# Final down-projection of the dense FFN in layer 0: residual kept in ACC, splits and squares per whole channel row, new square buffers, later PLE weight load

A Trainium2 kernel in raw Bass, reviewed for correctness before it was run.

## The reference

~~~python
import jax
import jax.numpy as jnp
from jax import lax
import numpy as np
D_MODEL = 1024
BATCH = 1
SEQ = 1024
DEPTH = 2
DEC_BATCH = 8
DEC_SEQ = 8
PAST_LEN = 8192
PAGE_SIZE = 128
N_BRANCH = 4
D_BRANCH = D_MODEL // N_BRANCH
N_GROUPS = 4
GROUP_DIM = D_BRANCH // N_GROUPS
CONV_A_W = 3
CONV_B_W = 31
POOL_WINDOWS = (2, 4, 8, 16)
POOL_MAX = 16
CHUNK = 128
D_PLE = 256
D_FF = 2816
N_EXPERTS = 8
TOP_K = 2
D_FF_EXPERT = 3584
N_DENSE = (DEPTH + 1) // 2
N_MOE = DEPTH // 2
EPS = 1e-6
OFF_A_H = 0
OFF_A_B = OFF_A_H + D_BRANCH
OFF_A_C = OFF_A_B + D_BRANCH
OFF_CF_A = OFF_A_C + D_BRANCH
OFF_CF_B = OFF_CF_A + D_BRANCH
OFF_POOL = OFF_CF_B + D_BRANCH
OFF_U = OFF_POOL + D_BRANCH
OFF_V = OFF_U + D_BRANCH
OFF_GATE = OFF_V + D_BRANCH
IN_COLS = OFF_GATE + N_BRANCH * D_MODEL
kernel_name = 'gated_conv_pool_sgu_hybrid_step'
def _rmsnorm(x, g):
    xf = x.astype(jnp.float32)
    y = xf * lax.rsqrt(jnp.mean(xf * xf, axis=-1, keepdims=True) + EPS)
    return (y * g.astype(jnp.float32)).astype(x.dtype)
def _layernorm(x, g, b):
    xf = x.astype(jnp.float32)
    xc = xf - jnp.mean(xf, axis=-1, keepdims=True)
    var = jnp.mean(xc * xc, axis=-1, keepdims=True)
    y = xc * lax.rsqrt(var + EPS) * g.astype(jnp.float32) + b.astype(jnp.float32)
    return y.astype(x.dtype)
def _cols(z, off):
    return z[..., off:off + D_BRANCH]
def _causal_depthwise_conv(x, buf, w):
    width, ch = w.shape
    xp = jnp.concatenate([buf.astype(x.dtype), x], axis=1)
    y = lax.conv_general_dilated(xp, w.astype(x.dtype)[:, None, :], window_strides=(1,), padding='VALID',
                                 dimension_numbers=('NWC', 'WIO', 'NWC'), feature_group_count=ch)
    return y, xp[:, xp.shape[1] - (width - 1):]
def _multiscale_pool(z, buf, pos0, w_pool, scale):
    n, seq, _ = z.shape
    zp = jnp.concatenate([buf.astype(z.dtype), z], axis=1)
    zf = zp.astype(jnp.float32).reshape(n, seq + POOL_MAX - 1, N_GROUPS, GROUP_DIM)
    cs = jnp.concatenate([jnp.zeros_like(zf[:, :1]), jnp.cumsum(zf, axis=1)], axis=1)
    top = cs[:, POOL_MAX:]
    pos = pos0 + jnp.arange(seq)
    means = []
    for g, w in enumerate(POOL_WINDOWS):
        s = top[:, :, g] - cs[:, POOL_MAX - w:POOL_MAX - w + seq, g]
        cnt = jnp.minimum(w, pos + 1).astype(jnp.float32)[None, :, None]
        means.append(s / cnt)
    pooled = jnp.stack(means, axis=2) - zf[:, POOL_MAX - 1:]
    y = jnp.einsum('blgc,gcd->blgd', pooled.astype(z.dtype), w_pool).reshape(n, seq, D_BRANCH)
    return y * scale, zp[:, zp.shape[1] - (POOL_MAX - 1):]
def _chunk_sgu(u, v, ws, bs):
    n, seq, _ = v.shape
    n_chunks = -(-seq // CHUNK)
    pad = n_chunks * CHUNK - seq
    vp = jnp.pad(v, ((0, 0), (0, pad), (0, 0))).reshape(n, n_chunks, CHUNK, N_GROUPS, GROUP_DIM)
    mask = jnp.tril(jnp.ones((CHUNK, CHUNK), dtype=bool))
    wm = jnp.where(mask, ws, 0).astype(v.dtype)
    s = jnp.einsum('gts,bnsgc->bntgc', wm, vp) + bs.T[:, :, None].astype(v.dtype)
    s = s.reshape(n, n_chunks * CHUNK, D_BRANCH)[:, :seq]
    last = ((seq - 1) // CHUNK) * CHUNK
    return u * s, v[:, last:]
def _swiglu(x, wg, wu, wd):
    h = jax.nn.silu(jnp.einsum('bld,df->blf', x, wg)) * jnp.einsum('bld,df->blf', x, wu)
    return jnp.einsum('blf,fd->bld', h, wd)
def _moe_swiglu(x, w_router, wg, wu, wd):
    shp = x.shape
    xt = x.reshape(-1, D_MODEL)
    logits = jnp.dot(xt.astype(jnp.float32), w_router.astype(jnp.float32))
    top_v, top_i = lax.top_k(logits, TOP_K)
    top_w = jax.nn.softmax(top_v, axis=-1)
    flat_e = top_i.reshape(-1)
    order = jnp.argsort(flat_e)
    tok = order // TOP_K
    xs = xt[tok]
    sizes = jnp.bincount(flat_e, length=N_EXPERTS).astype(jnp.int32)
    h = jax.nn.silu(lax.ragged_dot(xs, wg, sizes)) * lax.ragged_dot(xs, wu, sizes)
    ys = lax.ragged_dot(h, wd, sizes) * top_w.reshape(-1)[order][:, None].astype(x.dtype)
    y = jnp.zeros_like(xt).at[tok].add(ys)
    return y.reshape(shp)
def _trunk(x, p, buf_a, buf_b, buf_pool, pos0, W):
    n, seq, _ = x.shape
    if buf_a is None:
        buf_a = jnp.zeros((DEPTH, n, CONV_A_W - 1, D_BRANCH), x.dtype)
        buf_b = jnp.zeros((DEPTH, n, CONV_B_W - 1, D_BRANCH), x.dtype)
        buf_pool = jnp.zeros((DEPTH, n, POOL_MAX - 1, D_BRANCH), x.dtype)
    new_a, new_b, new_pool, new_v = [], [], [], []
    for i in range(DEPTH):
        xn = _rmsnorm(x, W['norm_mix_g'][i])
        z = jnp.einsum('bld,dk->blk', xn, W['w_in'][i])
        za = _cols(z, OFF_A_C) * _cols(z, OFF_A_H)
        ya, st_a = _causal_depthwise_conv(za, buf_a[i], W['conv_a_w'][i])
        br_a = _cols(z, OFF_A_B) * ya
        glu = _cols(z, OFF_CF_A) * jax.nn.sigmoid(_cols(z, OFF_CF_B))
        yb, st_b = _causal_depthwise_conv(glu, buf_b[i], W['conv_b_w'][i])
        br_b = jax.nn.silu(_layernorm(yb + W['conv_b_bias'][i], W['conv_b_ln_g'][i], W['conv_b_ln_b'][i]))
        br_c, st_p = _multiscale_pool(_cols(z, OFF_POOL), buf_pool[i], pos0, W['pool_w'][i], W['pool_scale'][i])
        v = _layernorm(_cols(z, OFF_V), W['sgu_ln_g'][i], W['sgu_ln_b'][i])
        br_d, st_v = _chunk_sgu(_cols(z, OFF_U), v, W['sgu_w'][i], W['sgu_b'][i])
        branches = jnp.stack([br_a, br_b, br_c, br_d], axis=2)
        proj = jnp.einsum('blic,icd->blid', branches, W['w_branch'][i])
        gates = jax.nn.sigmoid(z[..., OFF_GATE:].reshape(n, seq, N_BRANCH, D_MODEL))
        mixed = jnp.sum(gates * proj, axis=2)
        x = x + jnp.einsum('bld,de->ble', mixed, W['w_out'][i])
        xn = _rmsnorm(x, W['norm_ffn_g'][i])
        j = i // 2
        if i % 2 == 0:
            f = _swiglu(xn, W['ffn_w_gate'][j], W['ffn_w_up'][j], W['ffn_w_down'][j])
        else:
            f = _moe_swiglu(xn, W['router_w'][j], W['moe_w_gate'][j], W['moe_w_up'][j], W['moe_w_down'][j])
        x = x + f
        g = jax.nn.sigmoid(jnp.einsum('bld,de->ble', _rmsnorm(x, W['norm_ple_g'][i]), W['ple_w_gate'][i]))
        x = x + g * jnp.einsum('blp,pd->bld', p[i], W['ple_w_proj'][i])
        new_a.append(st_a)
        new_b.append(st_b)
        new_pool.append(st_p)
        new_v.append(st_v)
    y = _rmsnorm(x, W['final_norm_g'])
    return y, jnp.stack(new_a), jnp.stack(new_b), jnp.stack(new_pool), jnp.stack(new_v)
def setup_inputs(seed: int = 0) -> dict:
    key = jax.random.key(seed)
    ks = iter(jax.random.split(key, 48))
    def nrm(shape, scale=1.0):
        return jax.random.normal(next(ks), shape, jnp.float32) * scale
    def gain(shape):
        return 1.0 + 0.05 * nrm(shape)
    return {
        'x_prompt': nrm((BATCH, SEQ, D_MODEL)),
        'x_sample': nrm((DEC_BATCH, DEC_SEQ, D_MODEL)),
        'state_conv_a': nrm((DEPTH, DEC_BATCH, CONV_A_W - 1, D_BRANCH)),
        'state_conv_b': nrm((DEPTH, DEC_BATCH, CONV_B_W - 1, D_BRANCH)),
        'state_pool': nrm((DEPTH, DEC_BATCH, POOL_MAX - 1, D_BRANCH)),
        'p_prompt': nrm((DEPTH, BATCH, SEQ, D_PLE)),
        'p_sample': nrm((DEPTH, DEC_BATCH, DEC_SEQ, D_PLE)),
        'norm_mix_g': gain((DEPTH, D_MODEL)),
        'w_in': nrm((DEPTH, D_MODEL, IN_COLS), D_MODEL ** -0.5),
        'conv_a_w': nrm((DEPTH, CONV_A_W, D_BRANCH), CONV_A_W ** -0.5),
        'conv_b_w': nrm((DEPTH, CONV_B_W, D_BRANCH), CONV_B_W ** -0.5),
        'conv_b_bias': nrm((DEPTH, D_BRANCH), 0.02),
        'conv_b_ln_g': gain((DEPTH, D_BRANCH)),
        'conv_b_ln_b': nrm((DEPTH, D_BRANCH), 0.02),
        'pool_w': nrm((DEPTH, N_GROUPS, GROUP_DIM, GROUP_DIM), GROUP_DIM ** -0.5),
        'pool_scale': gain((DEPTH, D_BRANCH)),
        'sgu_ln_g': gain((DEPTH, D_BRANCH)),
        'sgu_ln_b': nrm((DEPTH, D_BRANCH), 0.02),
        'sgu_w': nrm((DEPTH, N_GROUPS, CHUNK, CHUNK), CHUNK ** -0.5),
        'sgu_b': gain((DEPTH, N_GROUPS, CHUNK)),
        'w_branch': nrm((DEPTH, N_BRANCH, D_BRANCH, D_MODEL), D_BRANCH ** -0.5),
        'w_out': nrm((DEPTH, D_MODEL, D_MODEL), D_MODEL ** -0.5),
        'norm_ffn_g': gain((DEPTH, D_MODEL)),
        'ffn_w_gate': nrm((N_DENSE, D_MODEL, D_FF), D_MODEL ** -0.5),
        'ffn_w_up': nrm((N_DENSE, D_MODEL, D_FF), D_MODEL ** -0.5),
        'ffn_w_down': nrm((N_DENSE, D_FF, D_MODEL), D_FF ** -0.5),
        'router_w': nrm((N_MOE, D_MODEL, N_EXPERTS), D_MODEL ** -0.5),
        'moe_w_gate': nrm((N_MOE, N_EXPERTS, D_MODEL, D_FF_EXPERT), D_MODEL ** -0.5),
        'moe_w_up': nrm((N_MOE, N_EXPERTS, D_MODEL, D_FF_EXPERT), D_MODEL ** -0.5),
        'moe_w_down': nrm((N_MOE, N_EXPERTS, D_FF_EXPERT, D_MODEL), D_FF_EXPERT ** -0.5),
        'norm_ple_g': gain((DEPTH, D_MODEL)),
        'ple_w_gate': nrm((DEPTH, D_MODEL, D_MODEL), D_MODEL ** -0.5),
        'ple_w_proj': nrm((DEPTH, D_PLE, D_MODEL), D_PLE ** -0.5),
        'final_norm_g': gain((D_MODEL,)),
    }
def reference(x_prompt, x_sample, state_conv_a, state_conv_b, state_pool, p_prompt, p_sample,
              norm_mix_g, w_in, conv_a_w, conv_b_w, conv_b_bias, conv_b_ln_g, conv_b_ln_b,
              pool_w, pool_scale, sgu_ln_g, sgu_ln_b, sgu_w, sgu_b, w_branch, w_out,
              norm_ffn_g, ffn_w_gate, ffn_w_up, ffn_w_down, router_w, moe_w_gate, moe_w_up, moe_w_down,
              norm_ple_g, ple_w_gate, ple_w_proj, final_norm_g):
    W = {
        'norm_mix_g': norm_mix_g, 'w_in': w_in, 'conv_a_w': conv_a_w, 'conv_b_w': conv_b_w,
        'conv_b_bias': conv_b_bias, 'conv_b_ln_g': conv_b_ln_g, 'conv_b_ln_b': conv_b_ln_b,
        'pool_w': pool_w, 'pool_scale': pool_scale, 'sgu_ln_g': sgu_ln_g, 'sgu_ln_b': sgu_ln_b,
        'sgu_w': sgu_w, 'sgu_b': sgu_b, 'w_branch': w_branch, 'w_out': w_out,
        'norm_ffn_g': norm_ffn_g, 'ffn_w_gate': ffn_w_gate, 'ffn_w_up': ffn_w_up, 'ffn_w_down': ffn_w_down,
        'router_w': router_w, 'moe_w_gate': moe_w_gate, 'moe_w_up': moe_w_up, 'moe_w_down': moe_w_down,
        'norm_ple_g': norm_ple_g, 'ple_w_gate': ple_w_gate, 'ple_w_proj': ple_w_proj,
        'final_norm_g': final_norm_g,
    }
    y_prompt, a_p, b_p, pool_p, v_p = _trunk(x_prompt, p_prompt, None, None, None, 0, W)
    y_sample, a_s, b_s, pool_s, v_s = _trunk(x_sample, p_sample, state_conv_a, state_conv_b, state_pool,
                                             PAST_LEN, W)
    return (y_prompt, y_sample, a_p, b_p, pool_p, v_p, a_s, b_s, pool_s, v_s)
_drawn_inputs = setup_inputs
def setup_inputs(seed=0):
    import zlib
    import numpy as np
    out = dict(_drawn_inputs(seed))
    spreads = {}
    factors = {'conv_b_bias': 2.92, 'conv_b_ln_b': 4.911, 'sgu_ln_b': 2.915, 'norm_ple_g': 3.63}
    for name, (base, spread) in spreads.items():
        noise = np.random.default_rng([zlib.crc32(name.encode()), seed]).standard_normal(out[name].shape)
        drawn = base * np.exp(spread * noise) if base else spread * noise
        out[name] = jnp.asarray(drawn.astype(out[name].dtype))
    for name, factor in factors.items():
        out[name] = (out[name] * factor).astype(out[name].dtype)
    return out
~~~

## The kernel before

This version passed the check below.

Parts that the change does not touch are left out, as marked.

~~~python
from contextlib import ExitStack, contextmanager
import concourse.bass as bass
from concourse import mybir
F32 = mybir.dt.float32
F32R = mybir.dt.float32r
I32 = mybir.dt.int32
U32 = mybir.dt.uint32
ALU = mybir.AluOpType
ACT = mybir.ActivationFunctionType
AXX = mybir.AxisListType.X
P = 128
D = 1024
KC = D // P
DEPTH = 2
SEQ = 1024
NSEQ, DSEQ = 8, 8
NTOK = SEQ + NSEQ * DSEQ
NT = -(-NTOK // P)
DB = 256
DFF = 2816
NE = 8
DFE = 3584
EPS = 1e-6
BLOCKS = ((0, 384), (384, 384), (768, 320))
GROUPS = 4
WINDOWS = (2, 4, 8, 16)
POOL_MAX = max(WINDOWS)
OFF_H, OFF_AB, OFF_AC, OFF_CFA, OFF_CFB, OFF_POOL, OFF_U, OFF_V, OFF_GATE = (DB * i for i in range(9))
BR_A, BR_B, BR_C, BR_D = range(4)
CAP = 336
EXTRA = -(-NTOK // CAP) - 1
PAIRS = 2 * NTOK
SLOTS = NE + PAIRS // CAP
FFN_GROUPS = DFF // 256
MOE_GROUPS = DFE // 256
XBLK = ((0, 128), (128, 128), (256, CAP - 256))
SIZES = tuple(range(232, CAP + 1, 8))
LIST = SLOTS + 2
L_EXPERT, L_ROW, L_SIZE, L_NUM = (LIST * i for i in range(4))
RAW, HL, BANKS, LOOK = 2, 4, 6, 3
OUTS = 6
GATHERS = 3
LEAF = 99
# ... lines 44 to 92 left out
def build(nc, A, O):
    es = ExitStack()
    sem = lambda name: es.enter_context(nc.semaphore(name))
# ... lines 96 to 107 left out
    XHI = sb("XHI", [P, KC, NTOK], F32R)
    XLO = sb("XLO", [P, KC, NTOK], F32R)
    WRAW = [sb(f"WRAW{i}", [P, 2048]) for i in range(RAW)]
    WHI_RING = sb("WHI", [P, HL, KC, P], F32R)
    WLO_RING = sb("WLO", [P, HL, KC, P], F32R)
    WHI = [WHI_RING[:, i] for i in range(HL)]
    WLO = [WLO_RING[:, i] for i in range(HL)]
    RSTD = sb("RSTD", [P, NTOK])
    T = [sb(f"T{i}", [P, 384]) for i in range(4)]
    IDF = sb("IDF", [P, P])
    IDR = sb("IDR", [P, P], F32R)
    TRIL = sb("TRIL", [P, P])
    ONES = sb("ONES", [P, P])
    PAR = sb("PAR", [P, 4 * 38 + 7 * KC])
    RTOK = sb("RTOK", [P, NT])
    EPSC = sb("EPSC", [P, 1])
    WIN = sb("WIN", [P, 2])
    WINV = sb("WINV", [P, 2])
    FIXT = sb("FIXT", [P, 2, 16])
    PH = place[0]
    END = nc.sbuf_usable_end
    XHF, XLF = XHI[:].bitcast(F32), XLO[:].bitcast(F32)
    MIXED = at("MIXED", [P, KC, NTOK], F32, PH)
    MLO = at("MLO", [P, KC, NTOK], F32R, PH)
    MHI = at("MHI", [P, KC, NTOK], F32R, PH + 34816)
# ... lines 133 to 144 left out
    V, SWRAW, BDRAW, WT, BD, BIAS, LNG, LNB, ST, PRS, NRS, BNS, MV, VR = sub.values()
    PA, PB, PC = 2, 30, 15
    WA, WB, WC = (p + SEQ + NSEQ * (p + DSEQ) for p in (PA, PB, PC))
    AR1 = PH + 34816
    GLU = at("GLU", [P, 2, WB], F32, AR1)
    SQB = at("SQB", [P, 2, NTOK], F32, AR1)
    up = lambda size: -(-size // 32) * 32
    YB = at("YB", [P, 2, NTOK], F32, AR1 + up(2 * WB * 4))
    AR2 = AR1 + up(2 * WB * 4) + 2 * NTOK * 4
    UB = at("UB", [P, 2, NTOK], F32, AR2)
    ZA = at("ZA", [P, 2, WA], F32, AR2)
    YA = at("YA", [P, 2, NTOK], F32, AR2 + up(2 * WA * 4))
    ZP = at("ZP", [P, 2, WC], F32, AR2)
    YP = at("YP", [P, 2, NTOK], F32, AR2 + up(2 * WC * 4))
    KEEP = at("KEEP", [P, 272], F32, PH + 72896)
    assert AR2 + up(2 * WC * 4) + 2 * NTOK * 4 <= PH + 72896
    XIN = at("XIN", [P, NT, D], F32, PH + 32768)
    SQS = at("SQS", [P, NTOK], F32, PH + 69632)
    PWR = [at(f"PWR{i}", [P, 2, P], F32, PH + 73984 + 1024 * i) for i in range(2)]
    PWL = [at(f"PWL{i}", [P, 2, P], F32R, PH + 73984 + 1024 * i) for i in range(2)]
    PWH = [at(f"PWH{i}", [P, 2, P], F32R, PH + 76032 + 1024 * i) for i in range(2)]
    halves_at = lambda name, low, high: tuple(at(name + x, [P, 2, NTOK], F32R, off) for x, off in (("HI", high), ("LO", low)))
    U_SPLIT = halves_at("U", AR2, AR2 + 2 * NTOK * 4)
    YA_SPLIT = halves_at("YA", AR2 + up(2 * WA * 4), AR2)
    YB_SPLIT = halves_at("YB", AR1 + up(2 * WB * 4), AR1)
    YP_SPLIT = halves_at("YP", AR2 + up(2 * WC * 4), AR2)
    assert AR2 + 4 * NTOK * 4 <= PH + 72896
    OUTST = at("OUTST", [120, DB], F32, PH + 78080)
    PBD = at("PBD", [P, 2, P], F32, PH + 78080 + 1024)
    assert PH + 78080 + 2048 <= END, (PH, END)
    ACC = at("ACC", [P, KC, NTOK], F32, PH)
    HHI = [at(f"HHI{i}", [P, 2, NTOK], F32R, PH + 34816 + 17408 * i) for i in range(2)]
    HLO = [at(f"HLO{i}", [P, 2, NTOK], F32R, PH + 34816 + 17408 * i + 8704) for i in range(2)]
    GS = at("GS", [P, 2, NTOK], F32, PH + 69632)
    XNEW = at("XNEW", [P, KC, NTOK], F32, PH)
    PTOK = at("PTOK", [P, NT, DB], F32, PH + 52224)
    PT = at("PT", [P, 2, NTOK], F32, PH + 34816)
    P_SPLIT = [halves_at("PT", PH + 34816, PH + 43520), halves_at("PTM", PH + 37888, PH + 46592)]
    PTS = [PT, at("PTM", [P, 2, NTOK], F32, PH + 37888)]
    PTILE = [at(f"PTILE{j}", [P, DB], F32, off) for j, off in enumerate(
        [names["RSTD"] + 1024 * i for i in range(4)] + [names["T2"] + 1024 * i for i in range(3)] + [PH + 78080, PH + 79104])]
    YOUT = [at(f"YOUT{i}", [P, D], F32, PH + 34816 + 4096 * i) for i in range(OUTS)]
    o = [PH]
    def mo(name, shape, dt=F32):
        size = 4
        for s in shape[1:]:
            size *= s
# ... lines 192 to 194 left out
    XG = mo("XG", [P, 3, D])
    XSH = mo("XSH", [P, KC, CAP], F32R)
    XSL = mo("XSL", [P, KC, CAP], F32R)
    EHI = [mo(f"EHI{i}", [P, 2, CAP], F32R) for i in range(2)]
    ELO = [mo(f"ELO{i}", [P, 2, CAP], F32R) for i in range(2)]
    EG = mo("EG", [P, 2, CAP])
    EACC = mo("EACC", [P, KC, CAP])
    YT = [mo(f"YT{i}", [P, D]) for i in range(2)]
    YT.append(at("YT2", [P, D], F32, PH + 69632))
    LG = mo("LG", [P, NT, NE])
    MX = mo("MX", [P, NT, NE])
    IX = mo("IX", [P, NT, NE], U32)
    IXF = mo("IXF", [P, NT, NE])
    OH = [mo(f"OH{i}", [P, NT, NE]) for i in range(2)]
    SS = mo("SS", [P, NT, NE])
    CS = mo("CS", [P, NT, NE])
    TM = mo("TM", [P, NT, NE])
    POSF = mo("POSF", [P, 2, NT])
    POSI = mo("POSI", [P, 2, NT], I32)
    TW = mo("TW", [P, 2, NT])
    CNT = mo("CNT", [P, NE])
    BASE = at("BASE", [P, NE], F32, PH + 80000)
    ITEMS = mo("ITEMS", [1, 4 * LIST], I32)
    assert o[0] <= PH + 69632, o[0] - PH
    NJ = NE * (EXTRA + 1)
    lo = PH + 73984 + 4096
    XF = [at(f"XF{i}", [P, KC, P], F32, PH + 4096 * i) for i in range(7)]
    LGT = at("LGT", [2 * NE, NTOK], F32, PH + 28672)
    MASK = at("MASK", [P, CAP], F32, lo)
    IDT = at("IDT", [P, NT, 4], I32, PH + 80128)
    LPICK = at("LPICK", [SLOTS, 3, NJ], F32, PH + 33024)
    LSEL = at("LSEL", [SLOTS, NJ], F32, PH + 33408)
    LDIAG = at("LDIAG", [SLOTS, 3, SLOTS], F32, PH + 33536)
    assert 28672 + 4 * NTOK <= 33024 and 12 * SLOTS <= 256 and 4 * NJ <= 128
    IDX = at("IDX", [P, len(XBLK), 4], I32, PH + 80288)
    SCRAP = at("SCRAP", [P, 1], F32, PH + 80352)
    assert PH + 80356 <= END
    o = [PH + 73984]
    RWS = mo("RWS", [P, KC, 2 * NE], F32R)
    RW = mo("RW", [P, KC, NE])
    IOT = mo("IOT", [P, NE])
    RANKS = mo("RANKS", [P, CAP])
    TRIS = mo("TRIS", [P, P])
    TWIN = mo("TWIN", [2 * NE, NE])
    C0 = mo("C0", [P, NT])
    IDS = mo("IDS", [P, len(XBLK)], I32)
    CAPS = mo("CAPS", [P, EXTRA])
    LEVEL = mo("LEVEL", [SLOTS, len(SIZES) - 1])
    SLI = mo("SLI", [SLOTS, 1])
    DESC = mo("DESC", [P, NE])
    FIRST = mo("FIRST", [P, NE])
    KEY = mo("KEY", [P, 4])
    FIRST_EXPERT = mo("FIRST_EXPERT", [1, 1], I32)
    LROW = mo("LROW", [SLOTS, 6, NJ])
    LOUT = mo("LOUT", [SLOTS, 4])
    assert o[0] <= lo
    LCMP = at("LCMP", [SLOTS, NJ, len(SIZES) - 1], F32, lo)
    ROWT = [at(f"ROWT{i}", [P, D], F32, off) for i, off in enumerate(
        [PH + 33792 + 4096 * i for i in range(3)] + [PH + 47232 + 4096 * i for i in range(4)] + [PH + 69632, names["RSTD"]])]
    YG = [[at(f"YG{i}{k}", [P, D], F32, PH + 8192 * i + 4096 * k) for k in range(2)] for i in range(GATHERS)]
    DG = at("DG", [P, 2, NT, P], F32, PH + 24576)
    TC = [at(f"TC{i}", [P, KC, P], F32, off) for i, off in enumerate((PH + 33792, PH + 57984))]
    assert 8192 * GATHERS <= 24576 and NT <= 9
    assert lo + 1920 <= PH + 80000 <= END - 4 * NE
    XR = nc.dram_tensor("token_rows", [NTOK, D], F32).ap()
    XS = nc.dram_tensor("sorted_tokens", [PAIRS + CAP, 4], I32).ap()
    YS = nc.dram_tensor("expert_rows", [PAIRS + CAP, D], F32).ap()
    PS = es.enter_context(nc.psum_tensor("PS", [P, 8, 512], F32))
    S = {n: sem(n) for n in (
# ... lines 264 to 274 left out
    T_MOE = 24 + 4 + len(ffn_l) + 4 + 24 + 4
    T_PLE = 24 + 4 + len(ffn_l)
# ... lines 277 to 279 left out
    R_CB, R_CA, R_BIAS, R_LG, R_LB, R_PS = 0, 31, 34, 35, 36, 37
# ... lines 281 to 284 left out
    def pieces(j, buf, pad):
# ... lines 286 to 290 left out
        if t0 + n > SEQ:
            s = buf[:, pad + SEQ:].rearrange("p (s t) -> p s t", s=NSEQ)[:, :, pad:]
            out.append((SEQ - t0, n - (SEQ - t0), s))
        return out
    def shaped(ap, like):
# ... lines 296 to 298 left out
    def groups(n):
        yield ("GU", 0)
        for g in range(1, n):
            yield ("GU", g)
            yield ("DN", g - 1)
        yield ("DN", n - 1)
    FFN_LOOP, MOE_LOOP = (FFN_GROUPS - 3) // 2, (MOE_GROUPS - 4) // 2
    assert FFN_GROUPS % 2 == 1 and MOE_GROUPS % 2 == 0
    Q_FFN = 3 * KC + 6 + 12 + 48 + 18 + 48 + 6 + 48 + 48 + 24
    Q_LAST_DOWN = Q_FFN + 12 + 36 * (FFN_GROUPS - 1)
    W_FFN = 3 * KC + KC + 3 * KC
    W_LAST_DOWN = W_FFN + 6 * FFN_GROUPS
    W_MIX1 = W_FFN + 6 * FFN_GROUPS + 3 * KC + 3 * KC
    MERGE_EARLY = (AR2 - (PH + 34816)) // (NTOK * 4)
    W_MOE = W_MIX1 + 3 * KC + KC + 3 * KC
    Q_MIX1 = Q_LAST_DOWN + 24 + 48 + 6 + 12 + 48 + 18 + 48 + 6 + 48 + 48
    def ffn_schedule(n, loops):
        steps = list(groups(n))
        return steps[:1], steps[1:5], steps[1 + 4 * loops:]
    def spacer(eng):
        eng.sem_inc(S["spacer"], 1)
    def load_p(q, tiles, l):
        for j in range(NT):
            n = tokens(j)
            src = A["p_prompt"][l, 0, j * P:(j + 1) * P, :] if j < NT - 1 else A["p_sample"][l].rearrange("s t d -> (s t) d")
# ... lines 324 to 326 left out
    def _(sp):
# ... lines 328 to 350 left out
        for l in range(DEPTH):
            w_in = A["w_in"][l]
            def gate_project(br):
                for j in range(4):
                    load(cols(w_in, OFF_GATE + br * D + j * DB))
# ... lines 356 to 389 left out
            else:
# ... lines 391 to 393 left out
                NF = DFE // P
# ... lines 395 to 432 left out
    def _(g):
# ... lines 434 to 482 left out
        for _ in range(24 + 4 - 2):
            fold()
        fold(), fold()
        with g.Fori(0, FFN_LOOP) as i:
            st = looped([tile], i, {tile: 6})
            for _ in range(6):
                fold()
        leave([tile], st, {tile: 6}, FFN_LOOP)
        kp[0] = tile.n
        while tile.n < 24 + 4 + len(ffn_l):
            fold()
        fold(), fold()
        for d in range(KC):
            for j, (t0, n) in enumerate(BLOCKS):
                w = W_LAST_DOWN + 3 * d + j
                g.wait_ge(S["split_hi"], w + 1)
                square, total = T[2 + w % 2][:, 0:n], SQS[:, t0:t0 + n]
                if d:
                    if j == 0:
                        g.wait_ge(S["squares_added"], 3 * d)
                    g.tensor_tensor(total, total, square, ALU.add).then_inc(S["squares_added"], 1)
                else:
                    g.tensor_copy(total, square).then_inc(S["squares_added"], 1)
        for _ in range(2):
            fold()
        fold(), fold()
        layer_params(1)
        for _ in range(24 + 4 - 2):
            fold()
        g.wait_ge(S["evicted"], Q_MIX1)
        g.dma_start(RW[:], A["router_w"][0].rearrange("(k p) e -> p k e", p=P)).then_inc(S["rw_loaded"], 16)
        for dst, pattern, base in ((IOT[:], [[1, NE]], 0), (RANKS[:], [[1, CAP]], 0), (CAPS[:], [[CAP, EXTRA]], CAP),
                                   (LEVEL[:], [[SIZES[1] - SIZES[0], len(SIZES) - 1]], SIZES[0]), (DESC[:], [[-1, NE]], 2 * NE),
                                   (LROW[:, 0, 0:NE * EXTRA], [[1, NE], [0, EXTRA]], 0), (LROW[:, 0, NE * EXTRA:NJ], [[1, NE]], 0)):
            g.iota(dst, pattern=pattern, base=base, channel_multiplier=0, allow_small_or_imprecise_dtypes=True).then_inc(S["consts"], 1)
# ... lines 518 to 520 left out
        g.wait_ge(S["ids_ready"], 1)
        for c, (r0, n) in enumerate(XBLK):
            g.indirect_dma_start(XG[0:n, c, :], None, XR[0:NTOK, :], bass.IndirectOffsetOnAxis(ap=IDS[0:n, c:c + 1], axis=0)).then_inc(S["xg_ready"], 16)
        g.wait_ge(S["pool_own"], 3)
        for j, (r0, n) in enumerate(XBLK):
            g.dma_start(XS[PAIRS + r0:PAIRS + r0 + n, :], IDT[0:n, j, :]).then_inc(S["scattered"], 16)
        g.wait_ge(S["places_ready"], 1)
# ... lines 528 to 537 left out
        with g.Fori(0, SLOTS) as it:
            with g.If(it < n_items):
# ... lines 540 to 542 left out
                for j, (r0, n) in enumerate(XBLK):
                    g.dma_start(IDX[0:n, j, :], XS[bass.ds(row + r0, n), :]).then_inc(S["idx_ready"], 16)
                g.wait_ge(S["idx_ready"], it * 48 + 48)
                spacer(g)
# ... lines 547 to 565 left out
    def _(pe):
# ... lines 567 to 573 left out
        def misc_bank():
# ... lines 575 to 577 left out
            return 6 + m.n % 2
        def product(bank, n, slot, hi, lo, splits=None):
            for k in range(KC):
                if splits is not None:
                    pe.wait_ge(S["split_done"], splits(k))
                wh, wl = WHI[slot][:, k, :], WLO[slot][:, k, :]
                pe.matmul(PS[:, bank, 0:n], wh, hi(k), start=(k == 0), stop=False)
                pe.matmul(PS[:, bank, 0:n], wh, lo(k), start=False, stop=False)
                ins = pe.matmul(PS[:, bank, 0:n], wl, hi(k), start=False, stop=(k == KC - 1))
            return ins
        def blocks_of(HI, LO, splits=None, between=()):
            slot = unit.n % HL
            for j, (t0, n) in enumerate(BLOCKS):
                b = open_bank()
                product(b, n, slot, lambda k: HI[:, k, t0:t0 + n], lambda k: LO[:, k, t0:t0 + n],
                        (lambda k: splits(j, k)) if splits else None).then_inc(q.next(), 1)
                if j < len(between):
                    between[j]()
        def column_unit(HI, LO, splits=None, between=()):
            use()
            blocks_of(HI, LO, splits, between)
# ... lines 599 to 613 left out
        sq, diag = Count(), Count()
        def gate_project(ready, count, Y, splits=None, between=()):
            def branch(t0, n):
                b = open_bank()
# ... lines 618 to 623 left out
            for d in range(KC):
# ... lines 625 to 632 left out
                else:
                    for t0, n in BLOCKS:
                        b = open_bank()
                        product(b, n, slot, lambda k: XHI[:, k, t0:t0 + n], lambda k: XLO[:, k, t0:t0 + n]).then_inc(q.next(), 1)
                        if t0 == 0:
                            pe.wait_ge(S["pw_lo"], pw.n + 1)
# ... lines 639 to 702 left out
        for l in range(DEPTH):
# ... lines 704 to 715 left out
            else:
                use()
                slot = unit.n % HL
                for j, (t0, n) in enumerate(BLOCKS):
                    pe.wait_ge(S["evicted"], KC * (j + 1))
                    b = open_bank()
                    product(b, n, slot, lambda k: XHI[:, k, t0:t0 + n], lambda k: XLO[:, k, t0:t0 + n]).then_inc(q.next(), 1)
                unit.n += 1
                column_unit(XHI, XLO, between=(spread,))
# ... lines 725 to 821 left out
            else:
# ... lines 823 to 906 left out
                last = MOE_GROUPS - 1
                def gate_up(rows, splits=None):
                    use()
                    b = open_bank()
                    product(b, rows, unit.n % HL, lambda k: XSH[:, k, 0:rows], lambda k: XSL[:, k, 0:rows], splits).then_inc(q.next(), 1)
                    unit.n += 1
                def add_down(rows, g, after=lambda d: None):
# ... lines 914 to 1082 left out
                for j in range(NT):
                    n = tokens(j)
                    pe.wait_ge(S[f"gathered{j % GATHERS}"], 32 * (j // GATHERS + 1))
                    for h in range(2):
                        b = open_bank()
                        dst = PS[:, b, 0:4 * P].rearrange("p (k t) -> p k t", k=4)[:, :, 0:n]
                        pe.matmul(dst, IDR[:], XHI[:, 4 * h:4 * h + 4, j * P:j * P + n], start=True, stop=False)
                        pe.matmul(dst, IDR[:], XLO[:, 4 * h:4 * h + 4, j * P:j * P + n], start=False, stop=False)
                        for k in range(4):
                            c0 = (4 * h + k) * P
                            for e in range(2):
                                ins = pe.matmul(PS[:, b, k * P:k * P + n], YG[j % GATHERS][e][0:n, c0:c0 + P], DG[0:n, e, j, 0:n], start=False,
                                                stop=(k == 3 and e == 1))
                        ins.then_inc(q.next(), 1)
                    if j:
                        sum_squares(j - 1)
                sum_squares(NT - 1).then_inc(m.next(), 1)
            if l == 0:
                last_down = W_FFN + 6 * FFN_GROUPS
                gate_project("p_ready", 1, P_SPLIT[0], splits=lambda j, k: last_down + 3 * k + j + 1,
                             between=(lambda: (p_columns([PTOK[:, i, :] for i in range(NT)]), stats()), spread))
            else:
                gate_project("p_ready", 2, P_SPLIT[1], splits=lambda j, k: hs.at(hs.n + min(6 * j + 6, 2 * NT)), between=(spread,))
        stats()
        pe.wait_ge(S["xnew_ready"], 3 * KC)
        for j in range(NT):
            n = tokens(j)
            for h in range(2):
                b = misc_bank() if h else open_bank()
                spacer(pe)
                for k in range(4):
                    ins = pe.transpose(PS[0:n, b, k * P:(k + 1) * P], XNEW[:, 4 * h + k, j * P:j * P + n], IDF[:])
                ins.then_inc((m if h else q).next(), 1)
    @block.scalar
    def _(act):
        halves, q, m = Count(S["hi_ready"]), Count(), Count()
        fold, req, split = Count(), Count(S["act_done"]), Count(S["split_hi"])
        scaled = Count(S["act_scaled"])
        kp = [0, kinds]
        def convert(misc=False):
# ... lines 1123 to 1126 left out
            if norm is not None and here:
                if half == 0:
# ... lines 1129 to 1131 left out
                    for k in range(KC):
                        act.activation(w[:, k, :], w[:, k, :], ACT.Copy, scale=gain(norm)[:, k:k + 1]).then_inc(scaled.next(), 1)
                    act.wait_ge(scaled.sem, scaled.at(scaled.n))
            elif norm is not None:
# ... lines 1136 to 1142 left out
            elif q.n:
                act.wait_ge(S["mm_done"], q.at(q.n))
            act.activation(WHI[halves.n % HL][:], raw_view(tile % RAW, half, kind), ACT.Copy).then_inc(halves.next(), 1)
        def serve(f):
            act.wait_ge(S["act_req"], req.at(req.n + 1))
            f().then_inc(req.next(), 1)
        def split_x(src, dst, n, added=None):
            act.wait_ge(S["split_req"], split.at(split.n + 1))
            act.activation(dst, src, ACT.Copy)
            if added is not None and added > 0:
                act.wait_ge(S["squares_added"], added)
            act.activation(T[2 + split.n % 2][:, 0:n], src, ACT.Square).then_inc(split.next(), 1)
        def norm_sqrt(count=D):
            serve(lambda: act.activation(RTOK[:], RTOK[:], ACT.Sqrt, bias=EPSC[:], scale=1.0 / count))
        def load_pw(w, u):
            if q.n:
                act.wait_ge(S["mm_done"], q.at(q.n))
# ... lines 1160 to 1164 left out
        def split_pw():
            act.wait_ge(S[f"pw_ready{pw.n % 2}"], 16 * (pw.n // 2 + 1))
            act.activation(PWH[pw.n % 2][:], PWR[pw.n % 2][:], ACT.Copy).then_inc(S["pw_hi"], 1)
            pw.n += 1
        pw_loads, pw = Count(), Count()
# ... lines 1170 to 1205 left out
        for t0, n in BLOCKS:
            for c in range(KC):
                act.wait_ge(S["mm_done"], q.n + 1)
                act.activation(XHI[:, c, t0:t0 + n], PS[:, q.n % BANKS, 0:n], ACT.Copy).then_inc(split.next(), 1)
                q.n += 1
        m.n += 2
# ... lines 1212 to 1214 left out
        for block, (t0, n) in enumerate(BLOCKS):
            tiles = range(t0 // P, -(-(t0 + n) // P))
            act.wait_ge(S[f"x_loaded{block}"], 16 * len(tiles))
            for j in tiles:
                w = tokens(j)
                act.activation(XIN[0:w, j, :], XIN[0:w, j, :], ACT.Square, accum_out=RTOK[0:w, j:j + 1]).then_inc(S["row_squares"], 1)
        convert()
        load_pw(A["w_branch"][0, BR_D], 0)
        for l in range(DEPTH):
# ... lines 1224 to 1269 left out
            def merge_high(d):
                act.wait_ge(S["split_req"], split.at(split.n + 1))
                act.activation(MHI[:, d, :], MIXED[:, d, :], ACT.Copy).then_inc(split.next(), 1)
            sigmoid_steps(wb[BR_C], None, after=lambda d: merge_high(d) if d < MERGE_EARLY else None)
            act.wait_ge(S["mm_done"], q.at(q.n))
# ... lines 1275 to 1284 left out
            if l == 0:
                m.n += 3
                def step(kind, g, last=False):
                    if kind == "GU":
                        for f in range(2):
                            convert()
                            q.n += 3
                            for t0, n in BLOCKS:
                                serve(lambda: act.activation(GS[:, f, t0:t0 + n], GS[:, f, t0:t0 + n], ACT.Silu))
                        for f in range(2):
                            convert()
                            q.n += 3
                            for t0, n in BLOCKS:
                                act.wait_ge(S["split_req"], split.at(split.n + 1))
                                act.activation(HHI[g % 2][:, f, t0:t0 + n], T[split.n % 2][:, 0:n], ACT.Copy).then_inc(split.next(), 1)
                    else:
                        convert()
                        if last:
                            load_pw(A["ple_w_proj"][0], 0)
                            for d in range(KC):
                                for j, (t0, n) in enumerate(BLOCKS):
                                    split_x(T[split.n % 2][:, 0:n], XHI[:, d, t0:t0 + n], n, added=3 * d + j - 1)
                        q.n += 24
                        convert()
                head, body, tail = ffn_schedule(FFN_GROUPS, FFN_LOOP)
                for s in head:
                    step(*s)
                cs = [halves, q, fold, req, split]
                per = {halves: 12, q: 72, fold: 4, req: 12, split: 12}
                with act.Fori(0, FFN_LOOP) as i:
                    st = looped(cs, i, per)
                    for s in body:
                        step(*s)
                leave(cs, st, per, FFN_LOOP)
# ... lines 1319 to 1321 left out
            else:
                act.wait_ge(S["scale_ready"], 1)
                for j in range(NT):
                    n = tokens(j)
                    for h in range(2):
                        act.wait_ge(S["mm_done"], q.n + 1)
                        src = PS[0:n, q.n % BANKS, :]
                        act.activation(ROWT[j][0:n, h * 512:h * 512 + 512], src, ACT.Copy, scale=RTOK[0:n, j:j + 1]).then_inc(S["evicted"], 1)
                        q.n += 1
                    act.wait_ge(S["evicted"], q.n)
# ... lines 1332 to 1345 left out
                def prepare(k):
                    act.wait_ge(S["misc_done"], m.at(m.n + 1))
                    act.sem_inc(S["spacer"], 1)
                    act.activation(XSH[:, k, :], PS[:, 6 + m.n % 2, 0:CAP], ACT.Copy, scale=gain(3)[:, k:k + 1]).then_inc(split.next(), 1)
                    m.n += 1
                def item_out(number, row):
                    act.wait_ge(S["ys_out"], number * 48)
                    for j, (r0, n) in enumerate(XBLK):
                        act.wait_ge(S["ys_full"], number * 3 + (j + 1))
                        act.dma_start(YS[bass.ds(row + r0, n), :], YT[j][0:n, :]).then_inc(S["ys_out"], 16)
                def step(kind, g, conv, between=lambda: None):
                    if kind == "GU":
# ... lines 1358 to 1361 left out
                        for f in range(2):
                            conv()
                            q.n += 1
                            act.wait_ge(S["split_req"], split.at(split.n + 1))
                            act.activation(EHI[g % 2][:, f, :], T[split.n % 2][:, 0:CAP], ACT.Copy).then_inc(split.next(), 1)
                    else:
                        conv()
# ... lines 1369 to 1423 left out
                for j in range(NT):
                    n = tokens(j)
                    for h in range(2):
                        act.wait_ge(S["mm_done"], q.at(q.n + 1))
                        act.sem_inc(S["spacer"], 1)
                        src = PS[:, q.n % BANKS, 0:4 * P].rearrange("p (k t) -> p k t", k=4)[:, :, 0:n]
                        act.activation(XHI[:, 4 * h:4 * h + 4, j * P:j * P + n], src, ACT.Copy).then_inc(split.next(), 1)
                        if j > 1 and h == 0:
                            act.wait_ge(S["sums_taken"], j - 1)
                        act.activation(TC[j % 2][:, 4 * h:4 * h + 4, 0:n], src, ACT.Square).then_inc(S["squared"], 1)
                        q.n += 1
                m.n += 1
# ... lines 1436 to 1441 left out
            for d in range(KC):
# ... lines 1443 to 1449 left out
                def squares(t0, n):
                    act.wait_ge(S["split_req"], split.at(split.n + 1))
                    x = XNEW[:, d, t0:t0 + n]
                    act.activation(T[2 + split.n % 2][:, 0:n], x, ACT.Square).then_inc(split.next(), 1)
                    if l == 1:
                        act.wait_ge(S["split_hi"], split.at(split.n))
                        act.sem_inc(S["spacer"], 1)
                        act.activation(x, x, ACT.Copy, scale=gain(6)[:, d:d + 1]).then_inc(S["xnew_ready"], 1)
                for j, (t0, n) in enumerate(BLOCKS):
                    if j == 2 and d < KC - 1:
# ... lines 1460 to 1464 left out
                    if last:
                        for k in range(KC):
                            act.wait_ge(S["split_req"], split.at(split.n + 1))
                            act.activation(XHI[:, k, t0:t0 + n], XNEW[:, k, t0:t0 + n], ACT.Copy).then_inc(split.next(), 1)
                if d == 0:
                    for t0, n in BLOCKS:
# ... lines 1471 to 1476 left out
        for j in range(NT):
# ... lines 1478 to 1481 left out
            act.sem_inc(S["spacer"], 1)
            act.activation(YOUT[j % OUTS][0:n, 512:D], PS[0:n, 6 + m.n % 2, :], ACT.Copy, scale=RTOK[0:n, j:j + 1]).then_inc(S["misc_free"], 1)
            m.n += 1
            act.wait_ge(S["misc_free"], m.at(m.n))
# ... lines 1486 to 1494 left out
    def _(dve):
# ... lines 1496 to 1512 left out
        pending = []
        def finish_x():
            if not pending:
                return
            d, j, src, n_req, low, add = pending.pop()
            t0, n = BLOCKS[j]
            dve.wait_ge(S["split_hi"], sreq.at(n_req))
            if low:
                v.do(dve.tensor_tensor(XLO[:, d, t0:t0 + n], src, XHF[:, d, t0:t0 + n], ALU.subtract), None if add else split)
# ... lines 1522 to 1529 left out
            v.sync()
        def split_x(d, j, src, low=True, add=True):
            dve.sem_inc(sreq.next(), 1)
            finish_x()
# ... lines 1534 to 1590 left out
        def merge_low(d):
            dve.wait_ge(S["split_hi"], split.at(split.n + 1))
            v.do(dve.tensor_tensor(MLO[:, d, :], MIXED[:, d, :], MHI[:, d, :].bitcast(F32), ALU.subtract), split)
        def gates(d, j, pulls=0):
# ... lines 1595 to 1601 left out
            return t[:, 0:n], req.n
        def gate_project(br_first, br_pulls, merge=False):
            def add_branch(d, j, t, served):
                t0, n = BLOCKS[j]
# ... lines 1606 to 1697 left out
        for j, (t0, n) in enumerate(BLOCKS):
            for c in range(KC):
                ps = main_ready()
                dve.wait_ge(S["split_hi"], sreq.n + 1)
                sreq.n += 1
                v.do(dve.tensor_tensor(XLO[:, c, t0:t0 + n], ps[:, 0:n], XHF[:, c, t0:t0 + n], ALU.subtract), q)
# ... lines 1704 to 1712 left out
        for l in range(DEPTH):
# ... lines 1714 to 1954 left out
            if l == 0:
# ... lines 1956 to 1959 left out
                def step(kind, g, last=False):
                    if kind == "GU":
                        for f in range(2):
                            convert()
                            for t0, n in BLOCKS:
                                ps = main_ready()
                                v.do(dve.tensor_tensor(GS[:, f, t0:t0 + n], ps[:, 0:n], RSTD[:, t0:t0 + n], ALU.mult), q)
                                v.sync()
                                dve.sem_inc(req.next(), 1)
                        for f in range(2):
                            convert()
                            for j, (t0, n) in enumerate(BLOCKS):
                                ps = main_ready()
                                t = T[sreq.n % 2][:, 0:n]
                                if f == 0 and j == 0:
                                    dve.wait_ge(S["act_done"], req.at(req.n))
                                v.do(dve.tensor_tensor(t, ps[:, 0:n], RSTD[:, t0:t0 + n], ALU.mult), q)
                                v.sync()
                                v.do(dve.tensor_tensor(t, t, GS[:, f, t0:t0 + n], ALU.mult))
                                v.sync()
                                dve.sem_inc(sreq.next(), 1)
                                dve.wait_ge(S["split_hi"], sreq.at(sreq.n))
                                v.do(dve.tensor_tensor(HLO[g % 2][:, f, t0:t0 + n], t, HHI[g % 2][:, f, t0:t0 + n].bitcast(F32), ALU.subtract), split)
                                v.sync()
                    else:
                        convert()
                        for d in range(KC):
                            for j, (t0, n) in enumerate(BLOCKS):
                                ps = main_ready()
                                if last:
                                    t = T[sreq.n % 2][:, 0:n]
                                    v.do(dve.tensor_tensor(t, ps[:, 0:n], ACC[:, d, t0:t0 + n], ALU.add), q)
                                    v.sync()
                                    split_x(d, j, t, add=False)
                                else:
                                    a = ACC[:, d, t0:t0 + n]
                                    v.do(dve.tensor_tensor(a, ps[:, 0:n], a, ALU.add), q)
                        finish_x()
                        v.sync()
                        convert()
                head, body, tail = ffn_schedule(FFN_GROUPS, FFN_LOOP)
                for s in head:
                    step(*s)
                cs = [conv, q, req, split, sreq, v.own]
                per = {conv: 12, q: 72, req: 12, split: 12, sreq: 12, v.own: 12}
                with dve.Fori(0, FFN_LOOP) as i:
                    st = looped(cs, i, per)
                    for s in body:
                        step(*s)
                leave(cs, st, per, FFN_LOOP)
                kp[0] += 12 * (FFN_LOOP - 1)
                for s in tail:
                    step(*s, last=(s == tail[-1]))
                dve.wait_ge(S["squares_added"], 3 * KC)
                dve.sem_inc(sqc.next(), 1)
            else:
                formed = Count(S["xf_ready"])
                def row_sums(j):
                    t = slice(j * P, j * P + tokens(j))
                    v.do(dve.tensor_tensor(XF[j][:, :, 0:tokens(j)], XHF[:, :, t], XLF[:, :, t], ALU.add), formed)
                row_sums(0)
                for j, (t0, n) in enumerate(BLOCKS):
                    if j:
                        row_sums(j)
                    if j == 2:
                        row_sums(3)
# ... lines 2026 to 2115 left out
                EXPERT, ROW, SIZE, ACTIVE, PLACE, OTHER = range(6)
# ... lines 2117 to 2180 left out
                def prepare(k):
                    dve.wait_ge(S["split_hi"], split.at(split.n + 1))
                    spacer(dve)
                    v.do(dve.scalar_tensor_tensor(XSL[:, k, :], PS[:, 6 + m.n % 2, 0:CAP], gain(3)[:, k:k + 1], XSH[:, k, :].bitcast(F32),
# ... lines 2185 to 2200 left out
                def step(kind, g, between=lambda d: None):
                    if kind == "GU":
# ... lines 2203 to 2209 left out
                        for f in range(2):
# ... lines 2211 to 2217 left out
                            convert()
                            dve.wait_ge(S["split_hi"], sreq.at(sreq.n))
                            v.do(dve.tensor_tensor(ELO[g % 2][:, f, :], t, EHI[g % 2][:, f, :].bitcast(F32), ALU.subtract), split)
                            v.sync()
# ... lines 2222 to 2295 left out
            for d in range(KC):
# ... lines 2297 to 2320 left out
                else:
                    for j in range(3):
# ... lines 2323 to 2327 left out
                        if last:
# ... lines 2329 to 2333 left out
                            for k in range(KC):
                                sreq.n += 1
                                dve.wait_ge(S["split_hi"], sreq.at(sreq.n))
                                v.do(dve.tensor_tensor(XLO[:, k, t0:t0 + n], XNEW[:, k, t0:t0 + n], XHF[:, k, t0:t0 + n], ALU.subtract), split)
                            v.sync()
# ... lines 2339 to 2352 left out
_INS = ["x_prompt", "x_sample", "state_conv_a", "state_conv_b", "state_pool", "p_prompt", "p_sample", "norm_mix_g", "w_in",
# ... lines 2354 to 2356 left out
_OUTS = [("y_p", (1, SEQ, D)), ("y_s", (NSEQ, DSEQ, D)),
         ("a_p", (DEPTH, 1, 2, DB)), ("b_p", (DEPTH, 1, 30, DB)), ("c_p", (DEPTH, 1, 15, DB)), ("v_p", (DEPTH, 1, P, DB)),
         ("a_s", (DEPTH, NSEQ, 2, DB)), ("b_s", (DEPTH, NSEQ, 30, DB)), ("c_s", (DEPTH, NSEQ, 15, DB)), ("v_s", (DEPTH, NSEQ, DSEQ, DB))]
def kernel(**inputs):
# ... lines 2361 to 2366 left out
    for name in _INS:
        x = _np.ascontiguousarray(inputs[name])
        arrays[f"in_{name}"] = x
        a[name] = nc.dram_tensor(f"in_{name}", x.shape, _mybir.dt.from_np(x.dtype), kind="ExternalInput").ap()
    for name, shape in _OUTS:
        o[name] = nc.dram_tensor(f"out_{name}", shape, _mybir.dt.float32, kind="ExternalOutput").ap()
# ... lines 2373 to 2376 left out
~~~

## The change

The last down-projection now adds its products into ACC in place. Each finished channel row is handed to ScalarE as one 1088-column split and square, and only row 7 stays in three blocks so that the next gate product can start early. This replaces 24 handshakes by 10. The squares alternate between the idle half of GS and the T0–T2 area. The first PLE projection load is moved to the point where its buffer, which shares that half of GS, is free.

~~~diff
--- before.py
+++ after.py
@@ -175,8 +175,9 @@
     ACC = at("ACC", [P, KC, NTOK], F32, PH)
     HHI = [at(f"HHI{i}", [P, 2, NTOK], F32R, PH + 34816 + 17408 * i) for i in range(2)]
     HLO = [at(f"HLO{i}", [P, 2, NTOK], F32R, PH + 34816 + 17408 * i + 8704) for i in range(2)]
     GS = at("GS", [P, 2, NTOK], F32, PH + 69632)
+    SQT = [GS[:, 1, :], at("SQT", [P, NTOK], F32, names["T0"])]
     XNEW = at("XNEW", [P, KC, NTOK], F32, PH)
     PTOK = at("PTOK", [P, NT, DB], F32, PH + 52224)
     PT = at("PT", [P, 2, NTOK], F32, PH + 34816)
     P_SPLIT = [halves_at("PT", PH + 34816, PH + 43520), halves_at("PTM", PH + 37888, PH + 46592)]
@@ -307,9 +308,10 @@
     Q_FFN = 3 * KC + 6 + 12 + 48 + 18 + 48 + 6 + 48 + 48 + 24
     Q_LAST_DOWN = Q_FFN + 12 + 36 * (FFN_GROUPS - 1)
     W_FFN = 3 * KC + KC + 3 * KC
     W_LAST_DOWN = W_FFN + 6 * FFN_GROUPS
-    W_MIX1 = W_FFN + 6 * FFN_GROUPS + 3 * KC + 3 * KC
+    LAST_ROWS = [(d, 0, NTOK) for d in range(KC - 1)] + [(KC - 1, t0, n) for t0, n in BLOCKS]
+    W_MIX1 = W_FFN + 6 * FFN_GROUPS + len(LAST_ROWS) + 3 * KC
     MERGE_EARLY = (AR2 - (PH + 34816)) // (NTOK * 4)
     W_MOE = W_MIX1 + 3 * KC + KC + 3 * KC
     Q_MIX1 = Q_LAST_DOWN + 24 + 48 + 6 + 12 + 48 + 18 + 48 + 6 + 48 + 48
     def ffn_schedule(n, loops):
@@ -491,19 +493,17 @@
         kp[0] = tile.n
         while tile.n < 24 + 4 + len(ffn_l):
             fold()
         fold(), fold()
-        for d in range(KC):
-            for j, (t0, n) in enumerate(BLOCKS):
-                w = W_LAST_DOWN + 3 * d + j
-                g.wait_ge(S["split_hi"], w + 1)
-                square, total = T[2 + w % 2][:, 0:n], SQS[:, t0:t0 + n]
-                if d:
-                    if j == 0:
-                        g.wait_ge(S["squares_added"], 3 * d)
-                    g.tensor_tensor(total, total, square, ALU.add).then_inc(S["squares_added"], 1)
-                else:
-                    g.tensor_copy(total, square).then_inc(S["squares_added"], 1)
+        for i, (d, t0, n) in enumerate(LAST_ROWS):
+            g.wait_ge(S["split_hi"], W_LAST_DOWN + i + 1)
+            square, total = SQT[i % 2][:, t0:t0 + n], GS[:, 0, t0:t0 + n]
+            if i:
+                if t0 == 0:
+                    g.wait_ge(S["squares_added"], i)
+                g.tensor_tensor(total, total, square, ALU.add).then_inc(S["squares_added"], 1)
+            else:
+                g.tensor_copy(total, square).then_inc(S["squares_added"], 1)
         for _ in range(2):
             fold()
         fold(), fold()
         layer_params(1)
@@ -1098,9 +1098,9 @@
                         sum_squares(j - 1)
                 sum_squares(NT - 1).then_inc(m.next(), 1)
             if l == 0:
                 last_down = W_FFN + 6 * FFN_GROUPS
-                gate_project("p_ready", 1, P_SPLIT[0], splits=lambda j, k: last_down + 3 * k + j + 1,
+                gate_project("p_ready", 1, P_SPLIT[0], splits=lambda j, k: last_down + k + 1 + (j if k == KC - 1 else 0),
                              between=(lambda: (p_columns([PTOK[:, i, :] for i in range(NT)]), stats()), spread))
             else:
                 gate_project("p_ready", 2, P_SPLIT[1], splits=lambda j, k: hs.at(hs.n + min(6 * j + 6, 2 * NT)), between=(spread,))
         stats()
@@ -1299,12 +1299,16 @@
                                 act.activation(HHI[g % 2][:, f, t0:t0 + n], T[split.n % 2][:, 0:n], ACT.Copy).then_inc(split.next(), 1)
                     else:
                         convert()
                         if last:
-                            load_pw(A["ple_w_proj"][0], 0)
-                            for d in range(KC):
-                                for j, (t0, n) in enumerate(BLOCKS):
-                                    split_x(T[split.n % 2][:, 0:n], XHI[:, d, t0:t0 + n], n, added=3 * d + j - 1)
+                            for i, (d, t0, n) in enumerate(LAST_ROWS):
+                                act.wait_ge(S["split_req"], split.at(split.n + 1))
+                                act.activation(XHI[:, d, t0:t0 + n], ACC[:, d, t0:t0 + n], ACT.Copy)
+                                if i > 1:
+                                    act.wait_ge(S["squares_added"], i - 1)
+                                act.activation(SQT[i % 2][:, t0:t0 + n], ACC[:, d, t0:t0 + n], ACT.Square).then_inc(split.next(), 1)
+                                if i == KC:
+                                    load_pw(A["ple_w_proj"][0], 0)
                         q.n += 24
                         convert()
                 head, body, tail = ffn_schedule(FFN_GROUPS, FFN_LOOP)
                 for s in head:
@@ -1982,20 +1986,29 @@
                                 v.do(dve.tensor_tensor(HLO[g % 2][:, f, t0:t0 + n], t, HHI[g % 2][:, f, t0:t0 + n].bitcast(F32), ALU.subtract), split)
                                 v.sync()
                     else:
                         convert()
+                        waiting = []
+                        def low_row():
+                            d, t0, n = waiting.pop(0)
+                            dve.wait_ge(S["split_hi"], sreq.at(sreq.n - len(waiting)))
+                            v.do(dve.tensor_tensor(XLO[:, d, t0:t0 + n], ACC[:, d, t0:t0 + n], XHF[:, d, t0:t0 + n], ALU.subtract), split)
                         for d in range(KC):
                             for j, (t0, n) in enumerate(BLOCKS):
                                 ps = main_ready()
-                                if last:
-                                    t = T[sreq.n % 2][:, 0:n]
-                                    v.do(dve.tensor_tensor(t, ps[:, 0:n], ACC[:, d, t0:t0 + n], ALU.add), q)
+                                a = ACC[:, d, t0:t0 + n]
+                                v.do(dve.tensor_tensor(a, ps[:, 0:n], a, ALU.add), q)
+                                row = (d, 0, NTOK) if j == len(BLOCKS) - 1 else None
+                                if d == KC - 1:
+                                    row = (d, t0, n)
+                                if last and row:
                                     v.sync()
-                                    split_x(d, j, t, add=False)
-                                else:
-                                    a = ACC[:, d, t0:t0 + n]
-                                    v.do(dve.tensor_tensor(a, ps[:, 0:n], a, ALU.add), q)
-                        finish_x()
+                                    dve.sem_inc(sreq.next(), 1)
+                                    waiting.append(row)
+                                    if len(waiting) > 1:
+                                        low_row()
+                        while waiting:
+                            low_row()
                         v.sync()
                         convert()
                 head, body, tail = ffn_schedule(FFN_GROUPS, FFN_LOOP)
                 for s in head:
@@ -2009,9 +2022,9 @@
                 leave(cs, st, per, FFN_LOOP)
                 kp[0] += 12 * (FFN_LOOP - 1)
                 for s in tail:
                     step(*s, last=(s == tail[-1]))
-                dve.wait_ge(S["squares_added"], 3 * KC)
+                dve.wait_ge(S["squares_added"], len(LAST_ROWS))
                 dve.sem_inc(sqc.next(), 1)
             else:
                 formed = Count(S["xf_ready"])
                 def row_sums(j):
~~~

## The check

The check is the build for the chip, then a run in the instruction-level simulator with its race detector on. The run must end, and the outputs must be finite and agree with the reference within bounds. The ways it can end:

A. it passes
B. a data race: two accesses to the same memory (SBUF, PSUM or DRAM) that nothing orders, a PSUM bank conflict among them
C. a semaphore race: a wait that different increments can meet, or an increment or clear that is not ordered with a wait and can change what the wait sees
D. deadlock or hang: instructions wait on each other for ever, whether the build finds the cycle, the simulator stops, or the run times out
E. NaN or inf turns up in an output or on the way
F. wrong values: finite, but they differ from the reference by more than the check allows
G. a read of memory that was never written or still holds another tile's data, or an access out of bounds
H. the build refuses the kernel: no space, an operand or instruction that the hardware rules do not allow, or a check of the builder such as low-precision accumulation
I. the chip stops the program with an error

## The review, before the run

**Counts.** LAST_ROWS has 7 + 3 = 10 entries. In the last step DVE raises `sreq` 10 times, ScalarE raises `split_hi` 10 times, and `low_row` raises `split` 10 times. `W_MIX1` now adds `len(LAST_ROWS)`, and `W_MOE` follows from it. The `evicted` and `mm_done` counts are unchanged, because all 24 blocks still go through `v.do(..., q)`.

PE waits for `last_down + k + 1`, plus j at k = 7. Rows 0–6 are counts 1–7, and the blocks of row 7 are 8, 9 and 10. This matches. A left-out literal of 24 in PE's `hs` would break it, but the visible code uses absolute constants.

**`low_row`.** After the second append, the pop leaves one entry. The wait is `sreq.at(sreq.n - 1)`, the older row. The closing loop waits for `sreq.n`. Both are right.

**ACC.** `v.sync()` precedes every request, so ScalarE reads a finished row. DVE then writes only other rows or other blocks. XNEW shares ACC's address, but DVE has waited for all ten squares before PLE. The Copy into XHI carries no increment and is covered by the later Square on the same engine, as before.

**SQT[1].** 4352 bytes from T0 cover T0, T1 and 320 columns of T2. DVE's last read of T is the HLO subtract, followed by `v.sync()` and a later request that ScalarE awaits. Later DVE uses follow `dve.wait_ge(S["squares_added"], len(LAST_ROWS))`.

**SQT[0] and the sum.** GS[:, 1] was last read by DVE before a split request that ScalarE awaited. GS[:, 0] has the address of SQS, so the statistics find the sum where they expect it.

**Ping-pong.** ScalarE at i waits for `squares_added >= i - 1`, so the reader of i − 2 is done. On GpSimd the running sum waits for `i` whenever t0 == 0. Entries 8 and 9 touch columns last written by i = 6, which the wait at i = 7 covers. The Trainium skill's "GPSIMD Engine Reference" says that program order alone is no barrier between the Q7 cores; the semaphore does not rely on program order at all.

**Moved load.** PWR[0] is PH+73984..75008, columns 0–255 of SQT[0]. The preceding 32 branch units keep slot parity at 0. At i = 8 ScalarE has waited for 7 additions, so the reader of row 6 is done. Entry 8 itself uses columns 384–767. The load is clear of it.

**Least trusted place.** Entry 8's columns 384–767 lie at PH+75520..77056. They overlap PWR[1] (PH+75008..76032) and all of PWH[0] (PH+76032..77056). The last wait in ScalarE's row loop is for 8 additions, so it does not cover GpSimd's ninth.

`split_pw()` into PWH[0], or the load of unit 1 into PWR[1], therefore needs a later edge. If ScalarE first serves a request that DVE sends after its wait for ten additions, such as `norm_sqrt`, the edge exists. The PLE prologue is left out. The gate rows need the norm before they are useful, so serving it first is the natural order, but no visible line proves it. If the split comes first, the race detector would object.

**Deadlock.** DVE's wait on row d−1 comes after row d is requested. ScalarE needs additions two rows back, and GpSimd needs only finished squares. The folds before GpSimd's loop keep their place. `load_pw` waits for `q.at(q.n)` before the 24 are added, which is already met.

**Numerics.** The per-element additions and the order of squares over d are unchanged. The shapes are legal 2-D slices, and no PSUM bank use changes.

Chances: A 0.61, B 0.23, C 0.02, D 0.06, E 0.01, F 0.03, G 0.02, H 0.02, I 0.00.
Forecast: A.

## The result

The version read memory that it had not written, or went out of bounds.

~~~text
RuntimeError: Attempt to read data for sbuf tensor SQS_97 (id: 54) accessed memory that's potentially conflicting with
  - GS_119 (line 99, 
~~~

## The repair

A later version passed the same check. Against the failing version:

~~~diff
--- before.py
+++ after.py
@@ -170,19 +170,19 @@
     YP_SPLIT = halves_at("YP", AR2 + up(2 * WC * 4), AR2)
     assert AR2 + 4 * NTOK * 4 <= PH + 72896
     OUTST = at("OUTST", [120, DB], F32, PH + 78080)
     PBD = at("PBD", [P, 2, P], F32, PH + 78080 + 1024)
     assert PH + 78080 + 2048 <= END, (PH, END)
     ACC = at("ACC", [P, KC, NTOK], F32, PH)
     HHI = [at(f"HHI{i}", [P, 2, NTOK], F32R, PH + 34816 + 17408 * i) for i in range(2)]
     HLO = [at(f"HLO{i}", [P, 2, NTOK], F32R, PH + 34816 + 17408 * i + 8704) for i in range(2)]
     GS = at("GS", [P, 2, NTOK], F32, PH + 69632)
-    SQT = [GS[:, 1, :], at("SQT", [P, NTOK], F32, names["T0"])]
+    SQT = [at(f"SQT{i}", [P, NTOK], F32, a) for i, a in enumerate((PH + 73984, names["T0"]))]
     XNEW = at("XNEW", [P, KC, NTOK], F32, PH)
     PTOK = at("PTOK", [P, NT, DB], F32, PH + 52224)
     PT = at("PT", [P, 2, NTOK], F32, PH + 34816)
     P_SPLIT = [halves_at("PT", PH + 34816, PH + 43520), halves_at("PTM", PH + 37888, PH + 46592)]
     PTS = [PT, at("PTM", [P, 2, NTOK], F32, PH + 37888)]
     PTILE = [at(f"PTILE{j}", [P, DB], F32, off) for j, off in enumerate(
         [names["RSTD"] + 1024 * i for i in range(4)] + [names["T2"] + 1024 * i for i in range(3)] + [PH + 78080, PH + 79104])]
     YOUT = [at(f"YOUT{i}", [P, D], F32, PH + 34816 + 4096 * i) for i in range(OUTS)]
     o = [PH]
@@ -490,19 +490,19 @@
             for _ in range(6):
                 fold()
         leave([tile], st, {tile: 6}, FFN_LOOP)
         kp[0] = tile.n
         while tile.n < 24 + 4 + len(ffn_l):
             fold()
         fold(), fold()
         for i, (d, t0, n) in enumerate(LAST_ROWS):
             g.wait_ge(S["split_hi"], W_LAST_DOWN + i + 1)
-            square, total = SQT[i % 2][:, t0:t0 + n], GS[:, 0, t0:t0 + n]
+            square, total = SQT[i % 2][:, t0:t0 + n], SQS[:, t0:t0 + n]
             if i:
                 if t0 == 0:
                     g.wait_ge(S["squares_added"], i)
                 g.tensor_tensor(total, total, square, ALU.add).then_inc(S["squares_added"], 1)
             else:
                 g.tensor_copy(total, square).then_inc(S["squares_added"], 1)
         for _ in range(2):
             fold()
         fold(), fold()
~~~

## Which parts matter

Each of these was run through the same check:

- only the part of the repair at lines 179 to 179 (from `SQT = [GS[:, 1, :], at("SQT", [P, NTOK], F32, names["T0"])]`) of the failing version: read memory that it had not written, or went out of bounds, as before
- only the part of the repair at lines 499 to 499 (from `square, total = SQT[i % 2][:, t0:t0 + n], GS[:, 0, t0:t0 + n]`) of the failing version: passed the check

## Why

The fault is one line of GpSimd's new loop:

`square, total = SQT[i % 2][:, t0:t0 + n], GS[:, 0, t0:t0 + n]`

Before the change the running sum of squares was written as `SQS[:, t0:t0 + n]`. The change moves the writes to `GS[:, 0, ...]` and touches no reader of the sum outside GpSimd's own loop. Some unchanged code still reads it as SQS, as the message shows: "Attempt to read data for sbuf tensor SQS_97".

**Same bytes, two tensors.** `SQS = at("SQS", [P, NTOK], F32, PH + 69632)` and `GS = at("GS", [P, 2, NTOK], F32, PH + 69632)` start at the same address. NTOK is 1024 + 64 = 1088, so a row takes 4352 bytes. Column c of `GS[:, 0, :]` and column c of `SQS` both lie at PH + 69632 + 4c. The sum is therefore where a reader of SQS would look.

The simulator also keeps track of which tensor the bytes belong to.

**Order of events.**
1. In the FFN steps DVE and ScalarE write GS, so these bytes belong to GS.
2. In the last down step GpSimd copies the row-0 squares into `GS[:, 0, 0:1088]` and adds the other nine entries there. Every write goes through GS, so the bytes still belong to GS.
3. DVE waits with `dve.wait_ge(S["squares_added"], len(LAST_ROWS))` and raises `sqc`.
4. A later read of the sum names SQS. Its bytes were last written as GS, and the simulator refuses the read, naming SQS_97 against GS_119.

The version before did not meet this. Its first pass, `g.tensor_copy(total, square)` for d = 0, rewrote all of SQS through SQS in three blocks, so SQS took the bytes over before anything read it.

**Which repair lines count.** The runs of parts decide. The line that writes `total` as `SQS[:, t0:t0 + n]`, alone, passed. At i = 0 the row is `(0, 0, NTOK)`, so that copy covers all 1088 columns through SQS. Every later read-modify-write and the final reader then name the same tensor.

The new `SQT` line, alone, failed as before. It gives the first square buffer its own tensor at PH + 73984, which is PH + 69632 + 4352, the very address of `GS[:, 1, :]`. Its writer and reader already used one name, so it has nothing to do with this fault.

The repair moves no byte, changes no value and adds no ordering. It makes the writes agree with the name the readers use. It is the right fix for the check, but it does not cure a wrong result, since the addresses give none.

**Not settled.** The reading instruction stands in lines left out, so its engine and place are not shown. The message is cut off after "(line 99,". No run shows the numbers the failing version would have produced without the check.

## On a chip

This fault by itself should do no harm on a chip, because both names give the same bytes and the semaphores are the same in the passing variant. This rests on the addresses in the code and on the Trainium skill's "SBUF — State Buffer", by which an operand is a start address with steps and counts and so carries no tensor name. Not run on a chip.

## The review in hindsight

The review looked at the right spot and closed it wrongly: "GS[:, 0] has the address of SQS, so the statistics find the sum where they expect it." It assumed that an equal address is enough for the check. It did not ask through which tensor those bytes had last been written.

The diff showed the trouble without a run. The old line wrote `SQS[:, t0:t0 + n]`, the new one writes `GS[:, 0, t0:t0 + n]`, and no changed line outside that loop moves a reader of the sum to GS. The review's own sentence took it that the statistics still read SQS. G got 0.02.

The place it trusted least, the overlap of entry 8 with PWR[1] and PWH[0], was not the fault. The variant with only the `total` line repaired keeps `SQT` on `GS[:, 1, :]`, with the same overlap, and it passed with the race detector on. The counts and the ping-pong between the square buffers held in that run too.

## What to carry to other kernels

When several tensors are placed by hand over the same bytes, check the reads for whether the last write went through the same tensor name, and not only whether the addresses agree. For a simulator that tracks which tensor the bytes belong to, a change that renames the destination of a write should rename its readers too, or first rewrite the range they read under the name they use. Search for every remaining use of the old name, because the reader that breaks can be outside the diff, as here.
